# A change to a kernel

A Trainium2 kernel in Tile. Each change is traced through the code before it is run; then its result is given, and at the end why.

## The inputs

From the reference program:

~~~python
D_MODEL = 1024
BATCH = 1
SEQ = 2048
DEPTH = 1
HEAD_DIM = 64
NA_HEADS = 8
NA_WIDTH = NA_HEADS * HEAD_DIM
GRID_W = 64
NA_ROWS_MAX = 8
NA_COLS = 16
SW_HEADS = 8
SW_KV_HEADS = 2
SW_GROUP = SW_HEADS // SW_KV_HEADS
SW_WIDTH = SW_HEADS * HEAD_DIM
SW_KV_WIDTH = SW_KV_HEADS * HEAD_DIM
SW_WINDOW = 128
SW_BLOCK = 128
MIX_WIDTH = NA_WIDTH + SW_WIDTH
IN_WIDTH = 3 * NA_WIDTH + SW_WIDTH + 2 * SW_KV_WIDTH
D_FF = 2816
CONV_W = 3
ROPE_THETA = 10000.0
EPS = 1e-6
NEG = -1e30
kernel_name = "hybrid_natten_swa_convffn_block"
_drawn_inputs = setup_inputs
def setup_inputs(seed: int = 0) -> dict:
    key = jax.random.key(seed)
    ks = jax.random.split(key, 20)
    L, D = DEPTH, D_MODEL
    def nrm(k, shape, scale):
        return jax.random.normal(k, shape, jnp.float32) * scale
    return {
        "x": nrm(ks[0], (BATCH, SEQ, D), 1.0),
        "c": nrm(ks[1], (BATCH, D), 1.0),
        "w_ada": nrm(ks[2], (L, D, 6 * D), 0.5 * D ** -0.5),
        "b_ada": nrm(ks[3], (L, 6 * D), 0.02),
        "g_attn": 1.0 + nrm(ks[4], (L, D), 0.02),
        "w_in": nrm(ks[5], (L, D, IN_WIDTH), D ** -0.5),
        "na_rpb": nrm(ks[6], (L, NA_HEADS, 2 * NA_ROWS_MAX - 1, 2 * NA_COLS - 1), 0.1),
        "sw_sink": nrm(ks[7], (L, SW_HEADS), 0.5),
        "g_na_out": 1.0 + nrm(ks[8], (L, NA_WIDTH), 0.02),
        "g_sw_out": 1.0 + nrm(ks[9], (L, SW_WIDTH), 0.02),
        "w_out": nrm(ks[10], (L, MIX_WIDTH, D), MIX_WIDTH ** -0.5),
        "g_ffn": 1.0 + nrm(ks[11], (L, D), 0.02),
        "w_up": nrm(ks[12], (L, D, 2 * D_FF), D ** -0.5),
        "conv_w": nrm(ks[13], (L, CONV_W, D_FF), CONV_W ** -0.5),
        "conv_b": nrm(ks[14], (L, D_FF), 0.02),
        "w_down": nrm(ks[15], (L, D_FF, D), D_FF ** -0.5),
        "g_final": 1.0 + nrm(ks[16], (D,), 0.02),
    }
def setup_inputs(seed=0):
    import zlib
    import numpy as np
    out = dict(_drawn_inputs(seed))
    spreads = {}
    factors = {'g_attn': 8.0,
     'na_rpb': 5.609,
     'sw_sink': 8.0,
     'g_na_out': 25.826,
     'g_sw_out': 24.909,
     'g_ffn': 8.0,
     'conv_b': 23.152,
     'g_final': 8.188}
    for name, (base, spread) in spreads.items():
        noise = np.random.default_rng([zlib.crc32(name.encode()), seed]).standard_normal(out[name].shape)
        drawn = base * np.exp(spread * noise) if base else spread * noise
        out[name] = __import__('jax').numpy.asarray(drawn.astype(out[name].dtype))
    for name, factor in factors.items():
        out[name] = (out[name] * factor).astype(out[name].dtype)
    return out
~~~

## The kernel

This version passes the check below. Parts that the changes do not touch are left out, as marked.

~~~python
from contextlib import ExitStack
import concourse.bass as bass
import concourse.tile as tile
from concourse import mybir
from concourse._compat import with_exitstack
F32 = mybir.dt.float32
F32R = mybir.dt.float32r
I32 = mybir.dt.int32
AF = mybir.ActivationFunctionType
ALU = mybir.AluOpType
P = 128
S = 2048
D = 1024
KC = D // P
NT = S // P
NG = S // 512
HD = 64
NAH = 8
GW = 64
FF = 2816
NF = FF // P
# ... lines 22 to 30 left out
NR = 23
# ... lines 32 to 61 left out
):
    nc = tc.nc
    PSUM = bass.MemoryType.PSUM
    DRAM = bass.MemoryType.DRAM
    V, A, G, T = nc.vector, nc.scalar, nc.gpsimd, nc.tensor
    cp = ctx.enter_context(tc.tile_pool(name="cp", bufs=1))
    dp = ctx.enter_context(tc.tile_pool(name="dp", bufs=1, space=DRAM))
    uid = [0]
    def nm(s):
        uid[0] += 1
        return f"{s}_{uid[0]}"
    banks = {}
    def open_banks(ph, **counts):
        banks.clear()
        for use, n in counts.items():
            banks[use] = ph.enter_context(
                tc.tile_pool(name=nm("bank_" + use), bufs=n, space=PSUM, reuse_waits="tile")
            )
    def bank(use):
        return banks[use].tile([P, 512], F32, tag=use, name=nm(use))
    def mm_tile():
        return bank("mm")
    def tr_tile():
        return bank("tr")
    def sb_pool(ph, name, bufs=1, side=None):
# ... lines 87 to 98 stand in the diff
        for (ah, al), (bh, bl) in pairs:
            for lhsT, rhs in ((ah, bh), (ah, bl), (al, bh)):
# ... lines 101 to 125 stand in the diff
    def rsqrt(pool, ss, n, scale):
        v = [pool.tile([P, n], F32, tag=f"rs_v{i}", name=nm("rs_v")) for i in range(3)]
        V.tensor_scalar(v[0], ss, scale, EPS, op0=ALU.mult, op1=ALU.add)
        h = pool.tile([P, n], I32, tag="rs_h", name=nm("rs_h"))
        V.tensor_scalar(h, v[0].bitcast(I32), 1, None, op0=ALU.logical_shift_right)
        z = pool.tile([P, n], F32, tag="rs_z", name=nm("rs_z"))
        V.tensor_scalar(z.bitcast(I32), h, -1.0, float(0x5F3759DF), op0=ALU.mult, op1=ALU.add)
        for i in (1, 2):
            V.tensor_scalar(v[i], v[0], 0.25**i, None, op0=ALU.mult)
        t = pool.tile([P, n], F32, tag="rs_t", name=nm("rs_t"))
        for i in range(3):
            if n == 1:
                V.scalar_tensor_tensor(t, z, v[i], z, op0=ALU.mult, op1=ALU.mult)
            else:
                V.tensor_tensor(t, z, z, op=ALU.mult)
                V.tensor_tensor(t, t, v[i], op=ALU.mult)
            V.scalar_tensor_tensor(z, t, -3.0, z, op0=ALU.add, op1=ALU.mult)
        return z
    naq = dp.tile([2, 512, S], F32, tag="naq", name="naq")
    nak = dp.tile([2, 512, S], F32, tag="nak", name="nak")
    nav = dp.tile([S, NAH * P], F32, tag="nav", name="nav")
    swq = dp.tile([NT, 2, HD, 2, 512], F32, tag="swq", name="swq")
    swk = dp.tile([HD, 2, 2, S], F32, tag="swk", name="swk")
    swv = dp.tile([S, 2 * P], F32, tag="swv", name="swv")
# ... lines 150 to 191 stand in the diff
        ap = sb_pool(ph, "ap", 2)
# ... lines 193 to 210 stand in the diff
                        "(k p) n -> p k n", p=P
# ... lines 212 to 236 stand in the diff
            T.matmul(p, ones, acc, start=True, stop=True)
            bb = ep.tile([P, 512], F32, tag="ada_b", name=nm("ada_b"), bufs=1)
            dma(bb, b_ada[0:1, jb * 512 : (jb + 1) * 512].broadcast_to([P, 512]))
# ... lines 240 to 259 stand in the diff
                V.tensor_tensor(lo, src, f(hi), op=ALU.subtract)
            else:
                V.scalar_tensor_tensor(lo, src, scale, f(hi), op0=ALU.mult, op1=ALU.subtract)
        def proj_T(gs, ws, dst, scale, blocked=False):
            for g in gs:
                hi, lo = hT[g]
                if blocked:
                    hi, lo = (t.rearrange("p k (i c j) -> p k c i j", c=4, j=16)[:, :, :, ::-1, :] for t in (hi, lo))
                for j in range(4):
                    ps = mm_tile()
                    js = slice(j * P, (j + 1) * P)
                    mm3(ps, 512, [((ws[k][0][:, js], ws[k][1][:, js]), (hi[:, k], lo[:, k])) for k in range(KC)])
                    e = ap.tile([P, 2, 512], F32R, tag="ev", name=nm("ev"))
                    split_out(ps, e[:, 0, :], e[:, 1, :], scale)
                    dma(
                        dst[:, j * P : (j + 1) * P, g * 512 : (g + 1) * 512].rearrange("l r t -> r l t"), e
                    )
        def proj_tile(n, ws, ncol):
            hi, lo = hT[n // 4]
            ts = slice((n % 4) * P, (n % 4 + 1) * P)
# ... lines 280 to 285 stand in the diff
                e = ap.tile([P, NAH, 2, HD], F32R, tag="ev", name=nm("ev"))
                pv = ps.rearrange("p (h d) -> p h d", d=HD)
                split_out(pv, e[:, :, 0, :], e[:, :, 1, :], 1.0)
                dst = nav.rearrange("(r c y) e -> r y c e", c=GW, y=4)
                dma(dst[n // 2, 2 * (n % 2) : 2 * (n % 2) + 2], e.rearrange("p h l d -> p (h l d)"))
        def rope(ps, n, nh):
            t = ps[:, : nh * HD].rearrange("p (h t e) -> p h t e", t=2, e=32)
            cos = rope_t[:, n, 0:32].unsqueeze(1).unsqueeze(1).broadcast_to([P, nh, 2, 32])
            ssn = rope_t[:, n, 32:96].rearrange("p (t e) -> p t e", t=2).unsqueeze(1).broadcast_to([P, nh, 2, 32])
            a = ap.tile([P, 512], F32, tag="ro_a", name=nm("ro_a"), bufs=1)
            b = ap.tile([P, 512], F32, tag="ro_b", name=nm("ro_b"), bufs=1)
            av = a[:, : nh * HD].rearrange("p (h t e) -> p h t e", t=2, e=32)
            bv = b[:, : nh * HD].rearrange("p (h t e) -> p h t e", t=2, e=32)
            V.tensor_tensor(av, t, cos, op=ALU.mult)
            V.tensor_tensor(bv, t[:, :, ::-1, :], ssn, op=ALU.mult)
            r = ap.tile([P, 512], F32, tag="ro_r", name=nm("ro_r"), bufs=3)
            G.tensor_tensor(r[:, : nh * HD], a[:, : nh * HD], b[:, : nh * HD], op=ALU.add)
            return r
        def swq_out(n, r):
            p = tr_tile()
            for j in range(4):
                T.transpose(p[:, j * P : (j + 1) * P], r[:, j * P : (j + 1) * P], ident)
            e = ap.tile([P, 2, 512], F32R, tag="ev", name=nm("ev"))
# ... lines 309 to 323 left out
                e = ap.tile([P, 2, 512], F32R, tag="ev", name=nm("ev"))
# ... lines 325 to 327 left out
        def proj_swkv(gs, ws, swq_last):
            last = []
            for n in range(4 * gs[0], 4 * gs[-1] + 4):
                if n % 4 == 0:
                    pk = tr_tile()
                ps = proj_tile(n, ws, 256)
# ... lines 334 to 340 left out
                if len(last) > 2:
                    swk_out(*last.pop(0))
            for u in last:
                swk_out(*u)
        def na_tables():
            raw = hps[1].tile([P, NR, 32], F32, tag="hhi", name="tb_raw")
            V.memset(raw, 0.0)
            for j in range(16):
                dma(raw[j : 112 + j + 1 : 16, 4:19, :], rpb[:, :, 15 - j : 47 - j])
            for i, dd in enumerate((b1u, b1i)):
                m = hps[1].tile([P, TLEN], F32, tag="hlo", name=nm("tb_m"))
                dma(m, k_namask[i])
                for s in range(3):
                    w = CW[s]
                    x0 = 8 if s == 0 else 0
                    seg = m[:, COFF[s] : COFF[s] + NR * w].rearrange("p (r x) -> p r x", x=w)
                    V.scalar_tensor_tensor(
# ... lines 358 to 387 stand in the diff
            proj_v(gs, load_w(1024, 512))
            if half == 1:
# ... lines 390 to 399 stand in the diff
    sw = {}
    def sw_begin():
        sw["mask"] = mask = kp_.tile([P, 3 * P], F32, tag="mask", name="mask", bufs=1)
        dma(mask, k_swmask)
        sw["sk"] = sk = kp_.tile([P, 8], F32, tag="sk", name="sk", bufs=1)
        dma(sk, sw_sink.broadcast_to([P, 8]))
        sw["nsk"] = nsk = kp_.tile([P, 8], F32, tag="nsk", name="nsk", bufs=1)
        V.tensor_scalar(nsk, sk, -1.0, None, op0=ALU.mult)
        sw["vsw"] = vsw = kp_.tile([P, NT, 2 * P], F32R, tag="vsw", name="vsw", bufs=1)
        for i in range(4):
            dma(vsw[:, 4 * i : 4 * i + 4, :], swv[i * 512 : (i + 1) * 512, :].rearrange("(n p) e -> p n e", p=P))
    def sw_load(n):
        j0, j1 = max(n - 1, 0), min(n + 2, NT)
# ... lines 413 to 415 left out
        kw = kp_.tile([P, 2, 2, 3 * P], F32R, tag="kw", name=nm("kw"))
        for i in range(2):
            dma(
                kw[i * HD : (i + 1) * HD, :, :, :nk],
# ... lines 420 to 426 left out
    with ExitStack() as ph:
        open_banks(ph, mm=2, po=2, tr=3, bk=1)
# ... lines 429 to 431 left out
        ep = sb_pool(ph, "ep_b", 3, side="right")
# ... lines 433 to 441 left out
        def load_tab(h, s):
            tb, w = tabs[s], CW[s]
            def src(t, ni, row, n):
# ... lines 445 to 466 left out
        def load_unit(h, cb, qk):
            w = COLS[cb]
            vt = ep.tile([P, 8, P], F32R, tag="vt", name=nm("vt"), bufs=3)
            src = nav[:, h * P : (h + 1) * P].rearrange("(r k) d -> k r d", k=4 * GW)
# ... lines 471 to 478 left out
        def na_scores(u, b):
            cb, (ta, kh, kl) = u["cb"], u["qk"]
            w = COLS[cb]
            ps = mm_tile()
# ... lines 483 to 500 left out
        def na_exp(u, b):
# ... lines 502 to 504 left out
            A.activation(
                pe[:, :n].rearrange("p (r c y) -> p r y c", c=w, y=4),
                u["st", b][:, :n].rearrange("p (r y c) -> p r y c", c=w, y=4), AF.Exp, bias=u["nmx"][:, b : b + 1], scale=-1.0,
                accum_out=u["sums"][:, b : b + 1],
# ... lines 509 to 516 left out
        def na_part(u, b, low):
            kp = 4 * COLS[u["cb"]]
            nch = ROWS[b] // 4
            hi, lo = (u[t][:kp, 4 * b : 4 * b + nch, :] for t in ("pth", "ptl"))
            src = u["tr", b][:kp, : nch * P].rearrange("p (k q) -> p k q", q=P)
# ... lines 522 to 572 left out
        engines = {getattr(mybir.EngineType, e) for e in ("PE", "DVE", "Activation", "SP")}
        def at(k):
            return (units[k // 4], k % 4) if 0 <= k < nblk else None
        with tc.manual_schedule(engines=engines):
            for i in range(nblk + 12):
# ... lines 578 to 611 left out
                    na_part(*at(i - 5), low=True)
                for step in range(4):
                    k = i - 11 - step
                    if k >= 0 and k % 4 == 0 and k < nblk:
                        na_out(units[k // 4], step)
                        if step == 3 and k // 4 % 8 == 7:
                            cs = slice(k // 32 * P, (k // 32 + 1) * P)
                            dma(nao[:, :, cs].rearrange("n p e -> p n e"), onat[:, :, cs])
    ss1 = cp.tile([P, NT], F32, tag="ss1", name="ss1")
    with ExitStack() as ph:
# ... lines 622 to 635 stand in the diff
                A.copy(hi, raw)
                G.tensor_tensor(lo, raw, f(hi), op=ALU.subtract)
            else:
                A.activation(hi, raw, AF.Copy, scale=gc)
                V.scalar_tensor_tensor(lo, raw, gc, f(hi), op0=ALU.mult, op1=ALU.subtract)
        def sw_scores(u, hd):
            nk = u["nj"] * P
            m0 = (u["j0"] - (u["n"] - 1)) * P
            ps = mm_tile()
            for i in range(2):
                T.matmul(
                    ps[:, :nk], u["ta"][:, hd % 2, hd // 2, :], u["kw"][:, hd // 4, i, :nk],
# ... lines 648 to 650 left out
            V.tensor_tensor_reduce(
                st[:, :nk], ps[:, :nk], sw["mask"][:, m0 : m0 + nk], 1.0, sw["nsk"][:, hd : hd + 1],
                ALU.add, ALU.min, u["nmx"][:, hd : hd + 1],
            )
            pe = sp.tile([P, 3 * P], F32, tag="pe", name=nm("pe"), bufs=4)
            A.activation(
                pe[:, :nk], st[:, :nk], AF.Exp, bias=u["nmx"][:, hd : hd + 1], scale=-1.0,
                accum_out=u["sums"][:, hd : hd + 1],
            )
            u["pe", hd] = pe
        def sw_probs(u, hd):
# ... lines 662 to 671 left out
            hi, lo = (t[:, :nj, e * P : (e + 1) * P] for t in u["pt"][g])
            src = tr[:, : nj * P].rearrange("p (k q) -> p k q", q=P)
# ... lines 674 to 699 left out
        def mix_part(u, i, src):
# ... lines 701 to 704 left out
            hi, lo = (t[:, 4 * i : 4 * i + 4, :] for t in u["mix"])
            A.copy(hi, trv)
            V.tensor_tensor(lo, trv, f(hi), op=ALU.subtract)
        def unit_rows(src, dst, ss):
            junk = lq.tile([P, 512], mybir.dt.bfloat16, tag="junk", name=nm("junk"), bufs=1)
# ... lines 710 to 712 left out
        def na_mix(u):
# ... lines 714 to 719 left out
            ss = sp.tile([P, 1], F32, tag="ss", name=nm("ss"))
# ... lines 721 to 725 left out
        def sw_norm(u):
# ... lines 727 to 732 left out
            on = lp.tile([P, 512], F32, tag="on", name=nm("on"))
            G.tensor_tensor(
                on.rearrange("p (h d) -> p h d", d=HD), osw.rearrange("p (h d) -> p h d", d=HD),
                es.unsqueeze(2).broadcast_to([P, 8, HD]), op=ALU.mult,
            )
            ss = sp.tile([P, 1], F32, tag="ss", name=nm("ss"))
            unit_rows(on, on, ss)
            u["on"] = on
        def out_proj(u, q):
            n, hf = u["n"], q // 4
            cs = slice(hf * 512, (hf + 1) * 512)
            mh, ml = u["mix"]
            if q == 0:
                u["xt"] = lq.tile([P, D], F32, tag="xt", name=nm("xt"))
                dma(u["xt"], xs[n * P : (n + 1) * P, :])
            if q % 4 == 0:
                u["ps"] = bank("op")
            ps, xt = u["ps"], u["xt"]
            for k in (2 * (q % 4), 2 * (q % 4) + 1):
                for i, (a, b) in enumerate(((mh, woh), (mh, wol), (ml, woh))):
                    T.matmul(ps, a[:, k, :], b[:, k, cs], start=(k == 0 and i == 0), stop=(k == 7 and i == 2))
# ... lines 754 to 762 stand in the diff
            for i in range(8 * NT + 20):
                if i < 8 * NT:
                    if i % 8 == 0 and 0 < i < 8 * NT - 8:
                        tl.append(sw_load(i // 8 + 1))
                    sw_scores(tl[i // 8], i % 8)
                if i < 8:
                    load_wout(i)
                k = i - 20
                if k >= 0:
                    out_proj(tl[k // 8], k % 8)
                k = i - 2
                if 0 <= k < 8 * NT:
                    sw_probs(tl[k // 8], k % 8)
                for g in range(2):
                    for lag, fn in ((7, sw_values), (8, sw_out)):
                        k = i - lag - 4 * g
                        if k % 8 == 0 and 0 <= k // 8 < NT:
                            fn(tl[k // 8], g)
                for lag, fn in ((9, na_mix), (12, sw_norm), (16, na_turned)):
                    k = i - lag
                    if k % 8 == 0 and 0 <= k // 8 < NT:
                        fn(tl[k // 8])
                k = i - 19
                if k % 8 == 0 and 0 <= k // 8 < NT:
                    mix_part(tl[k // 8], 1, tl[k // 8]["on"])
    kph.close()
    with ExitStack() as ph:
        open_banks(ph, mm=5, tr=3)
        hp0 = sb_pool(ph, "hp0", 1, side="right")
        lpr = sb_pool(ph, "lpr", 2, side="right")
        lp = sb_pool(ph, "lp2", 4)
        wp = sb_pool(ph, "wp2", 3)
        hpm = sb_pool(ph, "hpm")
        cvp = sb_pool(ph, "cvp", 2)
        h2 = []
        def turn(g, hp, xt):
# ... lines 799 to 814 stand in the diff
            wh, wl = w
# ... lines 816 to 827 stand in the diff
            for g in range(NG):
                gc = cvp.tile([P, 512], F32, tag="gc", name=nm("gc"))
                o = g * 512
                V.tensor_scalar(gc, gt[:, o : o + 512], cols_b[:, fc : fc + 1], None, op0=ALU.mult)
                for i in (1, 2):
                    V.scalar_tensor_tensor(
                        gc, gt[:, o + i : o + i + 512], cols_b[:, i * NF + fc : i * NF + fc + 1], gc,
                        op0=ALU.mult, op1=ALU.add,
                    )
                A.activation(gc, gc, AF.Silu, bias=cols_b[:, 3 * NF + fc : 3 * NF + fc + 1])
                ps = up(wv, g)
# ... lines 839 to 866 stand in the diff
                for g in range(NG):
                    gates(w2, g)
            for i in range(2):
                up_value(f0 + i, w2[i][1])
    with ExitStack() as ph:
        open_banks(ph, mm=8)
        wpe = sb_pool(ph, "wpe", 8, side="right")
        rp = sb_pool(ph, "rp", 3, side="right")
        fpe = sb_pool(ph, "fpe", 1)
        wpb = sb_pool(ph, "wpb", 6)
        fpl = sb_pool(ph, "fpl", 3)
        lp = sb_pool(ph, "lp3", 2)
        wpa = sb_pool(ph, "wpa", 10)
        cq = lp
        gate_f = cq.tile([P, D], F32, tag="gate_f", name="gate_f", bufs=1)
        dma(gate_f, gate_f_row.broadcast_to([P, D]))
        gfin = cq.tile([P, D], F32, tag="gfin", name="gfin", bufs=1)
        dma(gfin, g_final.rearrange("(o d) -> o d", o=1).broadcast_to([P, D]))
        ss2 = cq.tile([P, 2, NT], F32, tag="ss2", name="ss2", bufs=1)
        for hf in range(2):
            cs = slice(hf * 512, (hf + 1) * 512)
            ws = []
            for k in range(NF):
                raw = rp.tile([P, 512], F32, tag="dn_raw", name=nm("dn_raw"))
                dma(raw, w_down2[k * P : (k + 1) * P, cs])
                i = (hf * NF + k) % 24
                wp = wpe if i < 8 else wpa if i < 18 else wpb
                wh = wp.tile([P, 512], F32R, tag="dw_h", name=nm("dw_h"))
                wl = wp.tile([P, 512], F32R, tag="dw_l", name=nm("dw_l"))
                A.copy(wh, raw)
                V.tensor_tensor(wl, raw, f(wh), op=ALU.subtract)
                ws.append((wh, wl))
            for n in range(NT):
                rw = slice(n * P, (n + 1) * P)
# ... lines 901 to 917 stand in the diff
                V.tensor_tensor(x2, ps, gate_f[:, cs], op=ALU.mult)
                G.tensor_tensor(x2, x2, x1, op=ALU.add)
                A.activation(x1, x2, AF.Square, accum_out=ss2[:, hf, n : n + 1])
                if hf == 0:
                    dma(x2d[rw, :], x2)
                else:
                    xa = lp.tile([P, 512], F32, tag="xa", name=nm("xa"))
                    dma(xa, x2d[rw, :])
                    tot = lp.tile([P, 1], F32, tag="tot", name=nm("tot"))
                    V.tensor_tensor(tot, ss2[:, 0, n : n + 1], ss2[:, 1, n : n + 1], op=ALU.add)
                    r = rsqrt(lp, tot, 1, 1.0 / D)
                    V.tensor_scalar(r, r, -0.125, None, op0=ALU.mult)
                    y = lp.tile([P, D], F32, tag="y", name=nm("y"), bufs=1)
                    V.scalar_tensor_tensor(y[:, 0:512], xa, r, gfin[:, 0:512], op0=ALU.mult, op1=ALU.mult)
                    V.scalar_tensor_tensor(y[:, 512:D], x2, r, gfin[:, 512:D], op0=ALU.mult, op1=ALU.mult)
                    dma(outs[rw, :], y)
_INS = [
    "x", "c", "w_ada", "b_ada", "g_attn", "w_in", "na_rpb", "sw_sink", "g_na_out", "g_sw_out",
    "w_out", "g_ffn", "w_up", "conv_w", "conv_b", "w_down", "g_final",
]
_OUTS = [((1, S, D), "float32")]
def _shape_constants():
    import numpy as np
    ident = np.eye(P, dtype=np.float32)
    half = HD // 2
# ... lines 943 to 947 left out
    for s in range(3):
# ... lines 949 to 953 left out
        cs = np.clip(q - 8, 0, GW - 16)
# ... lines 955 to 962 left out
def kernel(**inputs):
# ... lines 964 to 975 left out
    for name, a in feed.items():
        arrays[f"in_{name}_dram"] = a
        args.append(nc.dram_tensor(f"in_{name}_dram", a.shape, _mybir.dt.from_np(a.dtype), kind="ExternalInput").ap())
    for i, (shape, dtype) in enumerate(_OUTS):
        dt = _mybir.dt.from_np(_np.dtype(dtype))
        args.append(nc.dram_tensor(f"out_{i}_dram", shape, dt, kind="ExternalOutput").ap())
# ... lines 982 to 985 left out
~~~

## The check

Each version is built for the chip and then run in the instruction-level simulator with its race detector on. The run must end, and the outputs must be finite and agree with the reference within bounds. A version can fail by a data race, a semaphore race, a deadlock, NaN or inf, wrong values, a read of memory that it has not written, or a refusal by the build. The simulator fills memory that was never written with NaN and refuses most reads of bytes that still belong to an earlier tile. Tile gives a tile its slot at its first write; tiles of one tag take their slots in the order in which the code first writes them, while other ready work may be reordered; a deadlock over slots is found when the kernel is built.

## Change 1, to the kernel above

~~~diff
--- before.py
+++ after.py
@@ -87,12 +87,12 @@
         return ph.enter_context(tc.tile_pool(name=name, bufs=bufs, side=side, reuse_waits="tile"))
     def f(ap):
         return ap.bitcast(F32)
-    def dma(dst, src):
+    def dma(dst, src, q=None):
         if dst.dtype == F32R:
             dst = f(dst)
         if src.dtype == F32R:
             src = f(src)
-        nc.sync.dma_start(dst, src)
+        (q or nc.sync).dma_start(dst, src)
     def mm3(ps, n, pairs):
         total = 3 * len(pairs)
         i = 0
@@ -101,25 +101,15 @@
                 T.matmul(ps[:, :n], lhsT, rhs, start=(i == 0), stop=(i == total - 1))
                 i += 1
     ident = cp.tile([P, P], F32, tag="ident", name="ident")
-    dma(ident, k_ident)
     ones = cp.tile([P, P], F32, tag="ones", name="ones")
-    V.memset(ones, 1.0)
     rows_a = cp.tile([P, P], F32, tag="rows_a", name="rows_a")
     rows_b = cp.tile([P, P], F32, tag="rows_b", name="rows_b")
     def rows_of(ap):
         return ap.rearrange("o (r p) -> (o r) p", p=P)
-    dma(rows_a[0:8], rows_of(c))
-    dma(rows_a[8:56], rows_of(b_ada))
-    dma(rows_a[56:64], rows_of(g_attn))
-    dma(rows_a[64:72], rows_of(g_ffn))
-    dma(rows_a[72:76], rows_of(g_na))
-    dma(rows_a[76:80], rows_of(g_sw))
-    dma(rows_b[0:66], conv_w.rearrange("o k (r p) -> (o k r) p", p=P))
-    dma(rows_b[66:88], rows_of(conv_b))
-    cols_a = cp.tile([P, 80], F32, tag="cols_a", name="cols_a")
-    cols_b = cp.tile([P, 88], F32, tag="cols_b", name="cols_b")
+    cols_a = cp.tile([P, 64], F32, tag="cols_a", name="cols_a")
+    cols_b = cp.tile([P, 104], F32, tag="cols_b", name="cols_b")
     sc = cp.tile([P, KC], F32, tag="sc", name="sc")
-    B_ADA, G_ATTN, G_FFN, G_MIX = 8, 56, 64, 72
+    B_ADA, G_ATTN, G_FFN, G_MIX = 8, 56, 88, 96
     modc = cp.tile([P, 32], F32, tag="modc", name="modc")
     gate_a = cp.tile([P, D], F32, tag="gate_a", name="gate_a")
     gate_f_row = dp.tile([1, D], F32, tag="gate_f_row", name="gate_f_row")
@@ -150,42 +140,71 @@
     b1u = dp.tile([P, TLEN], F32, tag="b1u", name="b1u")
     b1i = dp.tile([P, TLEN], F32, tag="b1i", name="b1i")
     nao = dp.tile([16, P, 512], F32, tag="nao", name="nao")
-    x1d = dp.tile([S, D], F32, tag="x1d", name="x1d")
+    x1d = [dp.tile([512, D], F32, tag=f"x1d{g}", name=f"x1d{g}") for g in range(NG)]
     x2d = dp.tile([S, 512], F32, tag="x2d", name="x2d")
-    ffd = dp.tile([NT, P, NF, P], F32, tag="ffd", name="ffd")
+    ffd = [
+        [dp.tile([4, P, NF // 2, P], F32, tag=f"ffd{g}{i}", name=f"ffd{g}{i}") for i in range(2)] for g in range(NG)
+    ]
     xs = x.rearrange("o s d -> (o s) d")
+    def x_rows(g):
+        return xs[g * 512 : (g + 1) * 512, :]
     outs = out.rearrange("o s d -> (o s) d")
     w_ada2 = w_ada.rearrange("o k n -> (o k) n")
     w_in2 = w_in.rearrange("o k n -> (o k) n")
     w_out2 = w_out.rearrange("o k n -> (o k) n")
     w_up2 = w_up.rearrange("o k n -> (o k) n")
     w_down2 = w_down.rearrange("o k n -> (o k) n")
-    def ln_load(pool, xpool, g, src, ss=None, nx=4):
-        xt = []
-        sst = pool.tile([P, 4], F32, tag="ln_ss", name=nm("ln_ss")) if ss is None else ss
+    def ln_tiles(xpool, nx, late=None):
+        return [
+            (late if late and t > 1 else xpool).tile(
+                [P, D], F32, tag="big", name=nm("ln_x"), bufs=2 if late and t > 1 else nx
+            )
+            for t in range(4)
+        ]
+    def ln_load(xt, src):
         for t in range(4):
-            xi = xpool.tile([P, D], F32, tag="big", name=nm("ln_x"), bufs=nx)
-            dma(xi, src[(4 * g + t) * P : (4 * g + t + 1) * P, :])
-            if ss is None:
-                junk = pool.tile([P, D], mybir.dt.bfloat16, tag="ln_j", name=nm("ln_j"), bufs=1)
-                A.activation(junk, xi, AF.Square, accum_out=sst[:, t : t + 1])
-            xt.append(xi)
-        r = rsqrt(pool, sst, 4, 1.0 / D)
+            dma(xt[t], src[t * P : (t + 1) * P, :])
+    def ln_squares(pool, xt):
+        ss = pool.tile([P, 4], F32, tag="ln_ss", name=nm("ln_ss"))
         for t in range(4):
-            V.tensor_scalar(xt[t], xt[t], r[:, t : t + 1], -0.125, op0=ALU.mult, op1=ALU.mult)
-        return xt
-    def ln_turn(pool, xt, hi, lo, a_col, s_col):
+            junk = pool.tile([P, D], mybir.dt.bfloat16, tag="ln_j", name=nm("ln_j"), bufs=1)
+            A.activation(junk, xt[t], AF.Square, accum_out=ss[:, t : t + 1])
+        return ss
+    def ln_norm(pool, xt, ss, on_act=False):
+        r = rsqrt(pool, ss, 4, 1.0 / D)
+        if on_act:
+            V.tensor_scalar(r, r, -0.125, None, op0=ALU.mult)
+        for t in range(4):
+            if on_act:
+                A.activation(xt[t], xt[t], AF.Copy, scale=r[:, t : t + 1])
+            else:
+                V.tensor_scalar(xt[t], xt[t], r[:, t : t + 1], -0.125, op0=ALU.mult, op1=ALU.mult)
+    def ln_tr(xt, kc):
+        p = tr_tile()
+        for t in range(4):
+            T.transpose(p[:, t * P : (t + 1) * P], xt[t][:, kc * P : (kc + 1) * P], ident)
+        return p
+    def ln_turn(pool, xt, hi, lo, a_col, s_col, nv=2, turned=None, act=0):
+        turned = turned or {}
         for kc in range(KC):
-            p = tr_tile()
-            for t in range(4):
-                T.transpose(p[:, t * P : (t + 1) * P], xt[t][:, kc * P : (kc + 1) * P], ident)
-            v = pool.tile([P, 512], F32, tag="ln_v", name=nm("ln_v"), bufs=2)
-            V.tensor_scalar(
-                v, p, modc[:, a_col + kc : a_col + kc + 1], modc[:, s_col + kc : s_col + kc + 1],
-                op0=ALU.mult, op1=ALU.add,
-            )
+            p = turned.pop(kc) if kc in turned else ln_tr(xt, kc)
+            v = pool.tile([P, 512], F32, tag="ln_v", name=nm("ln_v"), bufs=nv)
+            ac, sh = modc[:, a_col + kc : a_col + kc + 1], modc[:, s_col + kc : s_col + kc + 1]
+            if kc < act:
+                A.activation(v, p, AF.Identity, scale=ac, bias=sh)
+            else:
+                V.tensor_scalar(v, p, ac, sh, op0=ALU.mult, op1=ALU.add)
             A.copy(hi[:, kc, :], v)
-            (V if kc % 2 else G).tensor_tensor(lo[:, kc, :], v, f(hi[:, kc, :]), op=ALU.subtract)
+            (V if kc % 2 and kc >= act else G).tensor_tensor(lo[:, kc, :], v, f(hi[:, kc, :]), op=ALU.subtract)
+            yield
+    def interleave(*parts):
+        parts = list(parts)
+        while parts:
+            for it in list(parts):
+                try:
+                    next(it)
+                except StopIteration:
+                    parts.remove(it)
     with ExitStack() as ph:
         open_banks(ph, mm=5, tr=3)
         wp = sb_pool(ph, "wp", 11)
@@ -193,18 +212,14 @@
         hps = [sb_pool(ph, f"h{i}") for i in (2, 0, 1)]
         hps = [hps[1], hps[2], hps[0]]
         ep = sb_pool(ph, "ep", 2)
-        p_ = tr_tile()
-        T.transpose(p_[:, :80], rows_a[:80, :], ident[:80, :80])
-        V.tensor_copy(cols_a, p_[:, :80])
-        p_ = tr_tile()
-        T.transpose(p_[:, :88], rows_b[:88, :], ident[:88, :88])
-        V.tensor_copy(cols_b, p_[:, :88])
-        A.activation(sc, cols_a[:, 0:8], AF.Silu)
         rope_t = ap.tile([P, NT, 96], F32, tag="rope", name="rope_t", bufs=1)
-        def ada_load(jb):
+        def ada_tile(jb):
             hp = hps[1] if jb in (2, 3) else hps[2]
-            w = hp.tile([P, KC, 512], F32, tag="hhi" if jb % 2 else "hlo", name=nm("ada_w"))
-            for q in range(4):
+            return hp.tile([P, KC, 512], F32, tag="hhi" if jb % 2 else "hlo", name=nm("ada_w"))
+        def ada_load(jb, w=None, qs=range(4)):
+            if w is None:
+                w = ada_tile(jb)
+            for q in qs:
                 dma(
                     w[:, 2 * q : 2 * q + 2, :],
                     w_ada2[q * 2 * P : (q + 1) * 2 * P, jb * 512 : (jb + 1) * 512].rearrange(
@@ -212,25 +227,24 @@
                     ),
                 )
             return w
-        def ada_acc(w, k0=0):
+        def ada_acc(w):
             acc = ep.tile([P, 512], F32, tag="ada_acc", name=nm("ada_acc"))
-            V.tensor_scalar(acc, w[:, k0, :], sc[:, k0 : k0 + 1], None, op0=ALU.mult)
-            for kc in range(k0 + 1, KC):
+            V.tensor_scalar(acc, w[:, 0, :], sc[:, 0:1], None, op0=ALU.mult)
+            for kc in range(1, KC):
                 V.scalar_tensor_tensor(acc, w[:, kc, :], sc[:, kc : kc + 1], acc, op0=ALU.mult, op1=ALU.add)
             return acc
-        def ada_cols(ws, jb, dst, scale_of=None, npe=0):
+        def ada_turn(accs):
             p = tr_tile()
-            for i, w in enumerate(ws):
-                acc = ada_acc(w, npe)
+            for i, acc in enumerate(accs):
                 for m in range(4):
-                    ms = slice(m * P, (m + 1) * P)
-                    col = p[:, 4 * i + m : 4 * i + m + 1]
-                    for kc in range(npe):
-                        T.matmul(col, w[:, kc, ms], sc[:, kc : kc + 1], start=(kc == 0), stop=False)
-                    T.matmul(col, acc[:, ms], ones[:, 0:1], start=(npe == 0), stop=True)
-            V.tensor_tensor(dst, p[:, :8], cols_a[:, B_ADA + 4 * jb : B_ADA + 4 * jb + 8], op=ALU.add)
-            if scale_of is not None:
-                V.scalar_tensor_tensor(dst, dst, 1.0, scale_of, op0=ALU.add, op1=ALU.mult)
+                    T.matmul(p[:, 4 * i + m : 4 * i + m + 1], acc[:, m * P : (m + 1) * P], ones[:, 0:1], start=True, stop=True)
+            return p
+        def ada_shift(dst, p, jb):
+            n = dst.shape[1]
+            V.tensor_tensor(dst, p[:, :n], cols_a[:, B_ADA + 4 * jb : B_ADA + 4 * jb + n], op=ALU.add)
+        def ada_scale(dst, p, jb, g):
+            ada_shift(dst, p, jb)
+            V.scalar_tensor_tensor(dst, dst, 1.0, g, op0=ALU.add, op1=ALU.mult)
         def ada_row(jb, dst=None):
             acc = ada_acc(ada_load(jb))
             p = tr_tile()
@@ -240,20 +254,21 @@
             V.tensor_tensor(bb if dst is None else dst, p, bb, op=ALU.add)
             return bb
         hT = {}
+        def turn_h(g, xt, **kw):
+            hT[g] = tuple(hps[g % 3].tile([P, KC, 512], F32R, tag=t, name=nm(t)) for t in ("hhi", "hlo"))
+            return ln_turn(ep, xt, *hT[g], 8, 0, **kw)
         def make_h(g, xt):
-            hT[g] = tuple(hps[g % 3].tile([P, KC, 512], F32R, tag=t, name=nm(t)) for t in ("hhi", "hlo"))
-            ln_turn(ep, xt, *hT[g], 8, 0)
+            interleave(turn_h(g, xt))
+        def load_w_part(c0, n, kc, eng):
+            raw = ap.tile([P, n], F32, tag="w_raw", name=nm("w_raw"), bufs=3)
+            dma(raw, w_in2[kc * P : (kc + 1) * P, c0 : c0 + n])
+            wh = wp.tile([P, n], F32R, tag="w_hi", name=nm("w_hi"))
+            wl = wp.tile([P, n], F32R, tag="w_lo", name=nm("w_lo"))
+            A.copy(wh, raw)
+            eng.tensor_tensor(wl, raw, f(wh), op=ALU.subtract)
+            return wh, wl
         def load_w(c0, n):
-            ws = []
-            for kc in range(KC):
-                raw = ap.tile([P, n], F32, tag="w_raw", name=nm("w_raw"), bufs=3)
-                dma(raw, w_in2[kc * P : (kc + 1) * P, c0 : c0 + n])
-                wh = wp.tile([P, n], F32R, tag="w_hi", name=nm("w_hi"))
-                wl = wp.tile([P, n], F32R, tag="w_lo", name=nm("w_lo"))
-                A.copy(wh, raw)
-                (V if kc % 2 else G).tensor_tensor(wl, raw, f(wh), op=ALU.subtract)
-                ws.append((wh, wl))
-            return ws
+            return [load_w_part(c0, n, kc, V if kc % 2 else G) for kc in range(KC)]
         def split_out(src, hi, lo, scale):
             A.activation(hi, src, AF.Copy, scale=scale)
             if scale == 1.0:
@@ -280,6 +295,21 @@
             ps = mm_tile()
             mm3(ps, ncol, [((hi[:, k, ts], lo[:, k, ts]), (ws[k][0], ws[k][1])) for k in range(KC)])
             return ps
+        def proj_first(g, ws, dst, scale):
+            hi, lo = (t.rearrange("p k (i c j) -> p k c i j", c=4, j=16)[:, :, :, ::-1, :] for t in hT[g])
+            ps = [mm_tile() for j in range(4)]
+            for k in range(KC):
+                for j in range(4):
+                    wh, wl = (t[:, j * P : (j + 1) * P] for t in ws[k])
+                    for i, (a, b) in enumerate(((wh, hi), (wh, lo), (wl, hi))):
+                        T.matmul(ps[j], a, b[:, k], start=(k == 0 and i == 0), stop=(k == KC - 1 and i == 2))
+                yield
+            for j in range(4):
+                if j:
+                    yield
+                e = ap.tile([P, 2, 512], F32R, tag="ev", name=nm("ev"))
+                split_out(ps[j], e[:, 0, :], e[:, 1, :], scale)
+                dma(dst[:, j * P : (j + 1) * P, g * 512 : (g + 1) * 512].rearrange("l r t -> r l t"), e)
         def proj_v(gs, ws):
             for n in range(4 * gs[0], 4 * gs[-1] + 4):
                 ps = proj_tile(n, ws, 512)
@@ -358,30 +388,85 @@
                         seg, raw[:, :, x0 : x0 + w], -1.0, seg, op0=ALU.mult, op1=ALU.add
                     )
                 dma(dd, m)
-        aw = [ada_load(0)]
-        xt = ln_load(ep, ep, 0, xs)
-        aw += [ada_load(jb) for jb in (1, 2, 3)]
-        ada_cols(aw[:2], 0, modc[:, 0:8], npe=3)
-        ada_cols(aw[2:], 2, modc[:, 8:16], cols_a[:, G_ATTN : G_ATTN + 8], npe=3)
+        def mod_half(j, accs):
+            p = ada_turn(accs)
+            ada_shift(modc[:, 4 * j : 4 * j + 4], p, j)
+            ada_scale(
+                modc[:, 8 + 4 * j : 12 + 4 * j], p[:, 4:8], 2 + j, cols_a[:, G_ATTN + 4 * j : G_ATTN + 4 * j + 4]
+            )
+        def steps(*parts):
+            for it in parts:
+                next(it)
+        with tc.manual_schedule(engines={getattr(mybir.EngineType, e) for e in ("PE", "DVE", "Activation", "Pool", "SP")}):
+            V.memset(ones, 1.0)
+            xt = ln_tiles(ep, 4)
+            ln_load(xt, x_rows(0))
+            dma(ident, k_ident)
+            dma(rows_a[0:8], rows_of(c))
+            dma(rows_a[8:56], rows_of(b_ada))
+            dma(rows_a[56:64], rows_of(g_attn))
+            aw = [None] * 4
+            aw[0] = ada_load(0)
+            ss = ln_squares(ep, xt)
+            p_ = tr_tile()
+            T.transpose(p_[:, :64], rows_a[:64, :], ident[:64, :64])
+            V.tensor_copy(cols_a, p_[:, :64])
+            A.activation(sc, cols_a[:, 0:8], AF.Silu)
+            ln_norm(ep, xt, ss, True)
+            aw[2] = ada_load(2, qs=(0, 1))
+            ws = [load_w_part(0, 512, 0, G)]
+            ada_load(2, aw[2], (2, 3))
+            accs = [ada_acc(aw[i]) for i in (0, 2)]
+            ws += [load_w_part(0, 512, k, G) for k in (1, 2)]
+            turned = {k: ln_tr(xt, k) for k in (0, 1)}
+            mod_half(0, accs)
+            aw[1] = ada_load(1)
+            turned[2] = ln_tr(xt, 2)
+            turn = turn_h(0, xt, turned=turned, act=4)
+            first = proj_first(0, ws, naq, -0.125)
+            steps(turn, turn, turn, first, turn)
+            ws.append(load_w_part(0, 512, 3, G))
+            aw[3] = ada_load(3)
+            accs = [ada_acc(aw[i]) for i in (1, 3)]
+            steps(first, first)
+            turned[4] = ln_tr(xt, 4)
+            steps(first)
+            turned[5] = ln_tr(xt, 5)
+            mod_half(1, accs)
+            ws += [load_w_part(0, 512, k, G) for k in (4, 5, 6, 7)]
+            x1 = hps[2].tile([P, KC, 512], F32, tag="hlo", name="ln_x1").rearrange("p (t a) b -> p t (a b)", t=4)
+            x1 = [x1[:, t, :] for t in range(4)]
+            ln_load(x1, x_rows(1))
+            dma(rows_b[0:66], conv_w.rearrange("o k (r p) -> (o k r) p", p=P))
+            dma(rows_b[66:88], rows_of(conv_b))
+            dma(rows_b[88:96], rows_of(g_ffn))
+            dma(rows_b[96:100], rows_of(g_na))
+            dma(rows_b[100:104], rows_of(g_sw))
+            dma(rope_t, k_rope.rearrange("(n p) e -> p n e", p=P))
+            steps(turn, turn, turn, first, turn, first, first)
+            ss = ln_squares(ep, x1)
+            ln_norm(ep, x1, ss, True)
+            steps(first)
+            turn = turn_h(1, x1)
+            interleave(first, turn, proj_first(1, ws, naq, -0.125))
+            p_ = tr_tile()
+            T.transpose(p_[:, :104], rows_b[:104, :], ident[:104, :104])
+            V.tensor_copy(cols_b, p_[:, :104])
         for half in range(2):
             gs = (2 * half, 2 * half + 1)
-            ws = load_w(0, 512)
-            if half == 0:
-                make_h(0, xt)
-                proj_T((0,), ws, naq, -0.125, blocked=True)
-                make_h(1, ln_load(ep, ep, 1, xs))
-                proj_T((1,), ws, naq, -0.125, blocked=True)
-            else:
+            if half == 1:
+                ws = load_w(0, 512)
                 proj_T((2,), ws, naq, -0.125, blocked=True)
                 make_h(3, xt)
                 proj_T((3,), ws, naq, -0.125, blocked=True)
             proj_T(gs, load_w(512, 512), nak, 1.0)
             if half == 0:
-                dma(rope_t, k_rope.rearrange("(n p) e -> p n e", p=P))
                 for i in range(2):
                     ada_row(4 + i, gate_a[:, i * 512 : (i + 1) * 512])
-                ada_cols([ada_load(jb) for jb in (6, 7)], 6, modc[:, 16:24])
-                ada_cols([ada_load(jb) for jb in (8, 9)], 8, modc[:, 24:32], cols_a[:, G_FFN : G_FFN + 8])
+                p_ = ada_turn([ada_acc(ada_load(jb)) for jb in (6, 7)])
+                ada_shift(modc[:, 16:24], p_, 6)
+                p_ = ada_turn([ada_acc(ada_load(jb)) for jb in (8, 9)])
+                ada_scale(modc[:, 24:32], p_, 8, cols_b[:, G_FFN : G_FFN + 8])
                 for i in range(2):
                     gf = ada_row(10 + i)
                     dma(gate_f_row[:, i * 512 : (i + 1) * 512], gf[0:1, :])
@@ -390,10 +475,15 @@
                 na_tables()
             ws = load_w(1536, 512)
             if half == 0:
-                make_h(2, ln_load(ep, ep, 2, xs))
+                xt = ln_tiles(ep, 4)
+                ln_load(xt, x_rows(2))
+                ln_norm(ep, xt, ln_squares(ep, xt))
+                make_h(2, xt)
             last = proj_swq(gs, ws)
             if half == 0:
-                xt = ln_load(ep, ep, 3, xs)
+                xt = ln_tiles(ep, 4)
+                ln_load(xt, x_rows(3))
+                ln_norm(ep, xt, ln_squares(ep, xt))
             proj_swkv(gs, load_w(2048, 256), last)
     kph = ExitStack()
     kp_ = sb_pool(kph, "kp", 2)
@@ -622,14 +712,14 @@
         open_banks(ph, mm=2, po=1, op=2, tr=3)
         wop = sb_pool(ph, "wop")
         lq = sb_pool(ph, "lq", 2)
-        lp = sb_pool(ph, "lp", 2)
         sp = sb_pool(ph, "sp2", 2, side="right")
+        lp = sb_pool(ph, "lp", 2, side="right")
         woh = wop.tile([P, 8, D], F32R, tag="woh", name="woh")
         wol = wop.tile([P, 8, D], F32R, tag="wol", name="wol")
         def load_wout(kc):
             raw = lp.tile([P, D], F32, tag="wo_raw", name=nm("wo_raw"), bufs=3)
             dma(raw, w_out2[kc * P : (kc + 1) * P, :])
-            gc = cols_a[:, G_MIX + kc : G_MIX + kc + 1]
+            gc = cols_b[:, G_MIX + kc : G_MIX + kc + 1]
             hi, lo = woh[:, kc, :], wol[:, kc, :]
             if kc % 2:
                 G.tensor_scalar(raw, raw, gc, 1.0, op0=ALU.mult, op1=ALU.mult)
@@ -754,9 +844,9 @@
             if q % 4 == 3:
                 t = lq.tile([P, 512], F32, tag="gt", name=nm("gt"))
                 V.tensor_tensor(t, ps, gate_a[:, cs], op=ALU.mult)
-                G.tensor_tensor(xt[:, cs], xt[:, cs], t, op=ALU.add)
+                (V if n == NT - 1 else G).tensor_tensor(xt[:, cs], xt[:, cs], t, op=ALU.add)
             if q == 7:
-                dma(x1d[n * P : (n + 1) * P, :], xt)
+                dma(x1d[n // 4][n % 4 * P : (n % 4 + 1) * P, :], xt, A)
                 junk = lq.tile([P, D], mybir.dt.bfloat16, tag="junk2", name=nm("junk"), bufs=1)
                 A.activation(junk, xt, AF.Square, accum_out=ss1[:, n : n + 1])
         with tc.manual_schedule(engines={mybir.EngineType.PE}):
@@ -799,16 +889,19 @@
             h2.append(
                 tuple(hp.tile([P, KC, 512], F32R, tag=f"h2{i}{g}", name=f"h2{i}{g}") for i in "hl")
             )
-            ln_turn(lpr, xt, *h2[g], 24, 16)
-        def load(g, pool, nx):
-            return ln_load(lpr, pool, g, x1d, ss=ss1[:, 4 * g : 4 * g + 4], nx=nx)
-        def load_up(c0):
-            raw = lp.tile([P, KC, P], F32, tag="big", name=nm("up_raw"), bufs=4)
+            return ln_turn(lpr, xt, *h2[g], 24, 16, nv=3)
+        def load(g, pool, nx, late=None):
+            xt = ln_tiles(pool, nx, late)
+            ln_load(xt, x1d[g])
+            ln_norm(lpr, xt, ss1[:, 4 * g : 4 * g + 4])
+            return xt
+        def load_up(c0, pool=None, eng=None):
+            raw = (pool or lp).tile([P, KC, P], F32, tag="big", name=nm("up_raw"), bufs=6 if pool else 4)
             dma(raw, w_up2[:, c0 : c0 + P].rearrange("(k p) n -> p k n", p=P))
             wh = wp.tile([P, KC, P], F32R, tag="uw_h", name=nm("uw_h"))
             wl = wp.tile([P, KC, P], F32R, tag="uw_l", name=nm("uw_l"))
             A.copy(wh, raw)
-            G.tensor_tensor(wl, raw, f(wh), op=ALU.subtract)
+            (eng or G).tensor_tensor(wl, raw, f(wh), op=ALU.subtract)
             return wh, wl
         def up(w, g):
             ps = mm_tile()
@@ -816,12 +909,14 @@
             hi, lo = h2[g]
             mm3(ps, 512, [((wh[:, k, :], wl[:, k, :]), (hi[:, k, :], lo[:, k, :])) for k in range(KC)])
             return ps
-        def up_gate(fc):
-            return load_up(FF + fc * P), cvp.tile([P, S + 2], F32, tag="gt", name=nm("gt"))
+        def up_gate(fc, pool=None, eng=None):
+            return load_up(FF + fc * P, pool, eng), cvp.tile([P, S + 2], F32, tag="gt", name=nm("gt"))
+        def gate_ends(gt):
+            V.memset(gt[:, 0:1], 0.0)
+            V.memset(gt[:, S + 1 : S + 2], 0.0)
         def gate_cols(wg, gt, g):
             if g == 0:
-                V.memset(gt[:, 0:1], 0.0)
-                V.memset(gt[:, S + 1 : S + 2], 0.0)
+                gate_ends(gt)
             A.copy(gt[:, 1 + g * 512 : 1 + (g + 1) * 512], up(wg, g))
         def up_value(fc, gt):
             wv = load_up(fc * P)
@@ -839,28 +934,40 @@
                 fo = cvp.tile([P, 512], F32, tag="fo", name=nm("fo"))
                 V.tensor_tensor(fo, ps, gc, op=ALU.mult)
                 dma(
-                    ffd[4 * g : 4 * g + 4, :, fc, :].rearrange("n p t -> p n t"),
+                    ffd[g][fc // 11][:, :, fc % 11, :].rearrange("n p t -> p n t"),
                     fo.rearrange("p (n t) -> p n t", t=P),
                 )
         def gates(w2, g):
             for wg, gt in w2:
                 gate_cols(wg, gt, g)
-        with tc.high_priority(600):
-            xt = load(0, lp, 4)
-            w2 = [up_gate(i) for i in range(2)]
-            turn(0, hp0, xt)
-        with ExitStack() as xph:
-            xp = sb_pool(xph, "xp", 8)
-            xt1, xt2 = load(1, xp, 8), load(2, xp, 8)
-            gates(w2, 0)
-            turn(1, hpm, xt1)
-            gates(w2, 1)
-            xt = load(3, lp, 4)
-            turn(2, hpm, xt2)
-            gates(w2, 2)
-        hp3 = sb_pool(ph, "hp3")
-        turn(3, hp3, xt)
-        gates(w2, 3)
+        def gate_steps(w2, g):
+            hi, lo = h2[g]
+            for (wh, wl), gt in w2:
+                if g == 0:
+                    gate_ends(gt)
+                ps = mm_tile()
+                for k in range(KC):
+                    for i, (a, b) in enumerate(((wh, hi), (wh, lo), (wl, hi))):
+                        T.matmul(ps, a[:, k, :], b[:, k, :], start=(k == 0 and i == 0), stop=(k == KC - 1 and i == 2))
+                    if k % 2:
+                        yield
+                A.copy(gt[:, 1 + g * 512 : 1 + (g + 1) * 512], ps)
+        with tc.manual_schedule(engines={mybir.EngineType.PE}):
+            with ExitStack() as xph:
+                xp = sb_pool(xph, "xp", 6, side="right")
+                xpl = sb_pool(xph, "xpl", 2, side="right")
+                with tc.high_priority(600):
+                    xt = load(0, lp, 4)
+                    w2 = [up_gate(0, xp, V), up_gate(1, xp)]
+                    interleave(turn(0, hp0, xt))
+                    xt1 = load(1, xp, 6)
+                interleave(turn(1, hpm, xt1), gate_steps(w2, 0))
+                xt2 = load(2, xp, 6, late=xpl)
+                xt = load(3, lp, 4)
+                interleave(turn(2, hpm, xt2), gate_steps(w2, 1))
+            hp3 = sb_pool(ph, "hp3")
+            interleave(turn(3, hp3, xt), gate_steps(w2, 2))
+            interleave(gate_steps(w2, 3))
         for f0 in range(0, NF, 2):
             if f0:
                 w2 = [up_gate(f0 + i) for i in range(2)]
@@ -901,17 +1008,16 @@
                 ff = []
                 for i in range(2):
                     fp = fpe if (2 * n + i) % 4 == 0 else fpl
-                    ks = slice(11 * i, 11 * i + 11)
                     fr, fh, fl = (
                         fp.tile([P, 11, P], dt, tag=t, name=nm(t))
                         for t, dt in (("fr", F32), ("fh", F32R), ("fl", F32R))
                     )
-                    dma(fr, ffd[n, :, ks, :])
+                    dma(fr, ffd[n // 4][i][n % 4])
                     A.copy(fh, fr)
                     V.tensor_tensor(fl, fr, f(fh), op=ALU.subtract)
                     ff += [(fh[:, k, :], fl[:, k, :]) for k in range(11)]
                 x1 = lp.tile([P, 512], F32, tag="x1", name=nm("x1"))
-                dma(x1, x1d[rw, cs])
+                dma(x1, x1d[n // 4][n % 4 * P : (n % 4 + 1) * P, cs])
                 ps = mm_tile()
                 mm3(ps, 512, list(zip(ff, ws)))
                 x2 = lp.tile([P, 512], F32, tag="x2", name=nm("x2"))
~~~

### Trace

1. The diff, in order.
 - `dma` gains a queue `q`. `rows_a`/`cols_a` shrink to 64 columns and `cols_b` grows to 104, with `G_FFN`, `G_MIX` = 88, 96.
 - `x1d` becomes 4 DRAM tiles and `ffd` 4x2.
 - `ln_load` is split into `ln_tiles`, `ln_load`, `ln_squares`, `ln_norm`. `ln_turn` becomes a generator (tag `ln_v`), driven by `interleave` and `steps`.
 - `ada_cols` is split into `ada_turn`, `ada_shift`, `ada_scale`. `load_w_part` and `proj_first` (four `mm` banks) are new.
 - The first two row groups run under `manual_schedule` over PE, DVE, Activation, Pool and SP.
 - In the output phase `lp` moves right, `gc` comes from `cols_b`, and the last add goes to V.
 - In the FFN phase there are pools `xp`, `xpl`, and `gate_steps` under a PE manual order. The last phase reads the split DRAM tiles.

2. Are the moved columns filled? `rows_b` gets 0:66, 66:88, 88:96, 96:100, 100:104, which is 66+22+8+4+4 = 104 rows. The transpose reads `rows_b[:104]` and the copy fills `cols_b`. `cols_a` holds 8+48+8 = 64. The first `cols_b` reader is `ada_scale(modc[:, 24:32], ...)`, traced after the copy. These indices agree.

3. Are the modulation halves right? `mod_half(0, ...)` uses aw[0], aw[2]. The shift goes to modc 0:4 with bias columns 8:12, and the scale to 8:12 with bias columns 16:20 and gains 56:60. `mod_half(1, ...)` gives 4:8 with 12:16, and 12:16 with 20:24 and 60:64. Turn steps 0..3 come after the first half and 4..7 after the second. Each column is written before its use.

4. Does `turned` stay one object? At the first `next` it holds keys 0, 1, 2, so `turned or {}` keeps the caller's dict, and keys 4 and 5 added later are seen. `ws` grows by `+=` and `append`, both in place. `first` runs k=0 with ws 0..2 present, k=3 after `ws.append`, and k=4..7 after the last four.

5. SBUF slots at the start. aw[0], aw[1] take h2 `hlo`, `hhi`; aw[2], aw[3] take h1 `hlo`, `hhi`; hT[0] takes h0. `x1` takes h2 `hlo` after the accumulation of aw[0], which is traced earlier. Its view is [P,4,1024]. hT[1] takes h1 after both aw[2], aw[3] are consumed. `w_hi` needs 8 of 11. These waits all point backwards.

6. `tr` has three banks. `p_`, turned 0 and turned 1 fill them. The `mod_half(0)` bank takes `p_`'s slot after `V.tensor_copy`, and turned 2 waits for mod_half's V reads, already traced. Turned 4, turned 5 and the second mod bank follow likewise. No cycle here.

7. `mm` has five banks (`open_banks(ph, mm=5, tr=3)`). The `first` steps before the final interleave number 1 + 2 + 1 + 3 + 1 = 8, so k=0..7 have run and it stands at the yield after k=7. None of its four banks has been evacuated. Call them F0..F3; one bank is free.

8. `interleave(first, turn, proj_first(1, ws, naq, -0.125))`, run by hand.
 - Round 1: `first` evacuates F0 (`A.activation`, then V), reaches j=1 and yields. `turn` does kc=0: PE transposes, `V.tensor_scalar`, `A.copy`. The new generator does k=0 for all four j before its first yield.
 - Round 2: `first` evacuates F1. `turn` does kc=1. The new generator does k=1.
 - Round 3: `first` evacuates F2. `turn` does kc=2, and so on.

9. Can the new generator's k=0 obtain four banks? Its tiles N0..N3 are first written in code order. N0 takes the free bank, N1 needs F0 released, N2 needs F1 and N3 needs F2. All four sit in one step, `for j in range(4): ... T.matmul(ps[j], ...)`, ahead of the kc=1 transposes in the PE's traced order.

10. Can F0 and F1 be released at that point? Activation's order is evac F0, copy kc=0, evac F1, copy kc=1, evac F2. Copy kc=0 needs the kc=0 transposes, which precede N0 on the PE, so it runs. Evac F1 follows it directly, with its V half also ahead of V's kc=1 work. `ev` slots are released by SP stores that depend only on these evacuations. N0, N1 and N2 therefore proceed.

11. Can F2 be released? Evac F2 is behind `A.copy(hi[:, 1, :], v)` on Activation. That copy reads `v` of kc=1, written by `V.tensor_scalar(v, p, ac, sh, ...)` (act=0). That reads `p` from `ln_tr(xt, 1)`, whose transposes on the PE are behind the N3 matmuls. N3 waits for F2. The cycle is N3 matmul -> evac F2 -> copy kc=1 -> V scale kc=1 -> transpose kc=1 -> N3 matmul.

12. Could something loosen it? `turn_h(1, x1)` passes no `turned`, so kc=1 has no earlier transpose. PE, DVE and Activation are all in the engine set of `manual_schedule`, which keeps the traced order on each. The Trainium skill's PSUM and TensorE pages say ScalarE and VectorE queues are strict FIFO and matmuls run in program order, only weight loads being pulled ahead, so hardware would not break it either. The fifth bank is already spent on N0. Nothing depends on timing.

13. Remaining places. `xp` holds 2 raws plus 4 of `xt1`, six in all; `xt2` takes two of those after release and two from `xpl`. `ffd[g][fc // 11]` with `fc % 11` matches the reader `ffd[n // 4][i][n % 4]`. `x1d[n // 4]` rows match both readers. The store on queue A is tracked by DRAM tile. `cols_b` 96..103 serve `load_wout`. No fault arises in these.

14. Weighing. The one fault found is the bank cycle at N3, which holds on every schedule respecting the declared order and would be met while the build allocates slots, before any value is computed. The doubt left is how strictly `manual_schedule` orders. The forecast is a deadlock over the `mm` slots.

Verdict before the run: it deadlocks (chance of passing: 10 in 100).

### Result

The version deadlocked.

~~~text
DeadlockException: Deadlock detected!
Tile ada_w_157_1007 (needed by I-1008, InstDMACopy from kernel.py::95) is waiting for a slot of tag 'hlo' of pool 'h2' (bufs=1); all of that tag's slots are held by ln_x1_398.
Tile ada_b_164_1042 (needed by I-1043, InstDMACopy from kernel.py::95) is waiting for a slot of tag 'ada_b' of pool 'ep' (bufs=1); all of that tag's slots are held by ada_b_160_1023.
Tile ada_w_167_1059 (needed by I-1060, InstDMACopy from kernel.py::95) is waiting for a slot of tag 'hhi' of pool 'h2' (bufs=1); all of that tag's slots are held by ada_w_161_1026.
Tile w_hi_127_747 (needed by I-749, InstTensorCopy from kernel.py::267) is waiting for a slot of tag 'w_hi' of pool 'wp' (bufs=11); all of that tag's slots are held by w_hi_118_729, w_hi_121_735, w_hi_124_741, w_hi_22_180, w_hi_27_206, w_hi_30_212, w_hi_49_289, w_hi_58_376, w_hi_61_382, w_hi_64_388, w_hi_67_394.
Tile tb_raw_3236 (needed by I-3237, InstMemset from kernel.py::377) is waiting for a slot of tag 'hhi' of pool 'h1' (bufs=1); all of that tag's slots are held by hhi_86_517.
Tile mm_94_535 (needed by I-545, InstMatmult from kernel.py::305) is waiting for a slot of tag 'mm' of pool 'bank_mm_1' (bufs=5); all of that tag's slots are held by mm_44_264, mm_45_265, mm_91_532, mm_92_533, mm_93_534.
Tile w_raw_135_763 (needed by I-764, InstDMACopy from kernel.py::95) is waiting for a slot of tag 'w_raw' of pool 'ap' (bufs=3); all of that tag's slots are held by w_raw_126_745, w_raw_129_751, w_raw_132_757.
Tile ln_x_326_1923 (needed by I-1927, InstDMACopy from kernel.py::95) is waiting for a slot of tag 'big' of pool 'ep' (bufs=4); all of that tag's slots are held by ln_x_247_1490, ln_x_248_1491, ln_x_249_1492, ln_x_250_1493.
Tile tb_m_549_3254 (needed by I-3255, InstDMACopy from kernel.py::95) is waiting for a slot of tag 'hlo' of pool 'h1' (bufs=1); all of that tag's slots are held by hlo_87_518.
[cut]
~~~

## Trying a fix

Step 11 found this: `mm_94_535` is N3, `mm_44_264` and `mm_45_265` are F2 and F3, and `mm_91_532` to `mm_93_534` are N0 to N2. The second projection must start after two evacuation-and-turn pairs, so that F2's evacuation precedes N3 in trace order.

~~~diff
--- before.py
+++ after.py
@@ -449,4 +449,5 @@
             steps(first)
             turn = turn_h(1, x1)
+            steps(first, turn, first, turn)
             interleave(first, turn, proj_first(1, ws, naq, -0.125))
             p_ = tr_tile()
~~~

F0 and F1 are evacuated in the added steps and F2 in the first interleaved round, all traced before N0. With the spare bank that makes four, and none of those evacuations needs a transpose traced after N0. Turn kc=2 still precedes the new k=0, so operands stay ready. No tile is added and the five `mm` banks stay. The remaining risk is a later fault, in the FFN pools or elsewhere, that this deadlock hid. Chance of passing: 83 in 100.

The patched version passed the check.

The run confirms that the cycle is gone and no later check fails; the patched version was not run on a chip. The patch cures the fault and gives up two rounds of overlap. "Must start after two evacuation-and-turn pairs" is too strong: F2's evacuation need not precede N3 in the trace, as N2 got F1's bank from a later round. By the code one pair would do, untried.

## Why change 1 failed

A bank may be awaited from an evacuation traced later, provided that neither that evacuation nor anything ahead of it on its engines needs PE work behind the waiting matmul. The rule comes from the traced order that `manual_schedule` keeps; with `mm=5` and four banks still held, only N0 found a free bank. Before the change `proj_T` took one bank at a time and evacuated it before the next, and no manual order bound these lines.

On a chip. The build stops while the instructions are being ordered, so no program exists and nothing reaches a chip.

The trace in hindsight. Steps 7 to 11 decided it, and they hold.

Step 1 is false in "`rows_a`/`cols_a` shrink to 64 columns": `rows_a` stays `[P, P]`, with filled rows falling from 80 to 64, and only `cols_a` goes to `[P, 64]`. Nothing rests on it.

Step 14's doubt about how strictly `manual_schedule` orders is settled by the result as far as this cycle needs.

To carry over. When generators are interleaved under a manual order, list the PSUM banks the earlier one still holds, and check that each bank the new one first writes is released by work that does not wait for that write, directly or through any chain of data, slots and ordered engines; being traced behind the write is no fault in itself.
